# A change to a kernel

A Trainium2 kernel in Tile. Each change is traced through the code before it is run; then its result is given, and at the end why.

## The inputs

From the reference program:

~~~python
D_MODEL = 1024
BATCH = 1
SEQ = 2048
DEPTH = 1
D_MIX = D_MODEL
HEAD_DIM = 64
D_HYENA = D_MIX // 2
D_FOURIER = D_MIX - D_HYENA
N_HYENA_HEADS = D_HYENA // HEAD_DIM
N_FOURIER_GROUPS = D_FOURIER // HEAD_DIM
N_MIX_HEADS = N_HYENA_HEADS + N_FOURIER_GROUPS
D_IN_PROJ = 3 * D_HYENA + D_FOURIER
SHORT_CONV = 3
FILTER_EMB = 33
FILTER_BANDS = (FILTER_EMB - 1) // 2
FILTER_ORDER = 64
N_INNER_MLPS = 2
DECAY_FAST_PCT = 0.3
DECAY_SLOW_PCT = 1.5
DECAY_TARGET = 1e-2
N_GROUPS = 4
EXPERTS_PER_GROUP = 8
N_EXPERTS = N_GROUPS * EXPERTS_PER_GROUP
TOP_K = 2
D_EXPERT = D_MODEL // 2
MOE_BLOCK = 128
EPS = 1e-6
kernel_name = "hyena_fnet_hier_moe_block"
_drawn_inputs = setup_inputs
def setup_inputs(seed: int = 0) -> dict:
    key = jax.random.key(seed)
    ks = jax.random.split(key, 24)
    f32 = jnp.float32
    n = lambda k, shape, s: (jax.random.normal(k, shape, f32) * s)
    return {
        'x': n(ks[0], (BATCH, SEQ, D_MODEL), 1.0),
        'norm1_g': 1.0 + n(ks[1], (DEPTH, D_MODEL), 0.02),
        'w_in': n(ks[2], (DEPTH, D_MODEL, D_IN_PROJ), D_MODEL ** -0.5),
        'conv_w': n(ks[3], (DEPTH, SHORT_CONV, 3 * D_HYENA), SHORT_CONV ** -0.5),
        'conv_b': n(ks[4], (DEPTH, 3 * D_HYENA), 0.02),
        'f_w_in': n(ks[5], (DEPTH, FILTER_EMB, FILTER_ORDER), FILTER_EMB ** -0.5),
        'f_b_in': n(ks[6], (DEPTH, FILTER_ORDER), 0.1),
        'f_w_mid': n(ks[7], (DEPTH, N_INNER_MLPS, FILTER_ORDER, FILTER_ORDER), FILTER_ORDER ** -0.5),
        'f_b_mid': n(ks[8], (DEPTH, N_INNER_MLPS, FILTER_ORDER), 0.1),
        'f_freq': 1.0 + n(ks[9], (DEPTH, N_INNER_MLPS + 1, FILTER_ORDER), 0.1),
        'f_w_out': n(ks[10], (DEPTH, FILTER_ORDER, 2 * D_HYENA), FILTER_ORDER ** -0.5),
        'f_bias': n(ks[11], (DEPTH, D_HYENA), 1.0),
        'mix_g': 1.0 + n(ks[12], (DEPTH, D_MIX), 0.02),
        'w_out': n(ks[13], (DEPTH, D_MIX, D_MODEL), D_MIX ** -0.5),
        'norm2_g': 1.0 + n(ks[14], (DEPTH, D_MODEL), 0.02),
        'w_group': n(ks[15], (DEPTH, D_MODEL, N_GROUPS), D_MODEL ** -0.5),
        'b_group': n(ks[16], (DEPTH, N_GROUPS), 0.01),
        'w_router': n(ks[17], (DEPTH, N_GROUPS, D_MODEL, EXPERTS_PER_GROUP), D_MODEL ** -0.5),
        'b_router': n(ks[18], (DEPTH, N_GROUPS, EXPERTS_PER_GROUP), 0.01),
        'w_gate': n(ks[19], (DEPTH, N_EXPERTS, D_MODEL, D_EXPERT), D_MODEL ** -0.5),
        'w_up': n(ks[20], (DEPTH, N_EXPERTS, D_MODEL, D_EXPERT), D_MODEL ** -0.5),
        'w_down': n(ks[21], (DEPTH, N_EXPERTS, D_EXPERT, D_MODEL), D_EXPERT ** -0.5),
        'final_g': 1.0 + n(ks[22], (D_MODEL,), 0.02),
    }
def setup_inputs(seed=0):
    import zlib
    import numpy as np
    out = dict(_drawn_inputs(seed))
    spreads = {}
    factors = {'f_b_in': 4.553,
     'f_b_mid': 4.09,
     'f_freq': 4.988,
     'b_group': 8.0,
     'b_router': 4.119,
     'final_g': 2.823}
    for name, (base, spread) in spreads.items():
        noise = np.random.default_rng([zlib.crc32(name.encode()), seed]).standard_normal(out[name].shape)
        drawn = base * np.exp(spread * noise) if base else spread * noise
        out[name] = jnp.asarray(drawn.astype(out[name].dtype))
    for name, factor in factors.items():
        out[name] = (out[name] * factor).astype(out[name].dtype)
    return out
~~~

## The kernel

This version passes the check below. Parts that the changes do not touch are left out, as marked.

~~~python
import math
from contextlib import ExitStack
import numpy as np
import concourse.bass as bass
import concourse.tile as tile
from concourse import mybir
from concourse.masks import make_identity
F32 = mybir.dt.float32
F32R = mybir.dt.float32r
BF = mybir.dt.bfloat16
I32 = mybir.dt.int32
AF = mybir.ActivationFunctionType
ALU = mybir.AluOpType
AX = mybir.AxisListType
PSUM = bass.MemoryType.PSUM
DRAM = bass.MemoryType.DRAM
P = 128
L = 2048
D = 1024
DH = 512
NT = L // P
EPS = 1e-6
NE = 32
CAP = 160
DE = 512
DX = D + 16
MAXB = 64
NRAW = 16
NHL = 9
LOAD_AHEAD = 20
OVG = 4
OVD = 2
SKEW = (2, 3, 4)
GROUPS = {3: 4, 7: 4, 11: 4, 15: 4}
CUT_AHEAD = 6
MAGIC = 12582912.0
TWO_PI_A = 6.28125
TWO_PI_B = float(np.float32(2 * math.pi - 6.28125))
def _r11(x):
    u = np.ascontiguousarray(x, np.float32).view(np.uint32)
    return ((u + np.uint32(0x7FF) + ((u >> np.uint32(12)) & np.uint32(1))) & np.uint32(0xFFFFF000)).view(np.float32)
def _split(c):
    hi = _r11(c)
    return hi, _r11(c - hi.astype(np.float64))
def fft_tables(T):
    N = 2 * L
    r = np.arange(32)
    def first(n):
        ph = 2 * np.pi * ((n[..., None] * r) % N) / N
        w = np.stack([np.cos(ph), -np.sin(ph)], axis=-1)
        w[..., 0, 0] = 1.0
        w[..., 0, 1] = 1.0 - 2.0 * ((n // 64) % 2)
        return w.reshape(*n.shape, 64)
    g, m, a = np.arange(16), np.arange(4), np.arange(32)
    w = first(64 * a[None, :, None] + 16 * m[None, None, :] + g[:, None, None])
# ... lines 56 to 91 left out
def tables():
# ... lines 93 to 98 left out
    T = {"c_z": np.ascontiguousarray(z.T.astype(f))}
# ... lines 100 to 132 left out
    T["c_row"] = np.concatenate([np.arange(4, 0, -1), np.arange(8, 0, -1), 4096.0 * np.arange(NE), np.arange(P),
                                 np.tile(np.arange(P, CAP), 4)]).astype(f)
# ... lines 135 to 138 left out
def build(tc, I, out, dbg=None, upto=99):
    nc = tc.nc
    dbg = dbg or {}
    V, A, T, G, S = nc.vector, nc.scalar, nc.tensor, nc.gpsimd, nc.sync
    es = ExitStack()
    with es:
        dr = es.enter_context(tc.tile_pool(name="dr", bufs=1, space=DRAM))
        cp = es.enter_context(tc.tile_pool(name="cp", bufs=1))
        zT = dr.tile([L, DH], F32, name="zT")
        x0T = dr.tile([L, DH], F32, name="x0T")
        vS = dr.tile([4, P, L], F32, name="vS")
        YK = dr.tile([2 * L, DH], F32, name="YK")
        YZ = dr.tile([2 * L, DH], F32, name="YZ")
        Wp = dr.tile([4, P, 8, P], F32, name="Wp")
        RS = dr.tile([L + 1, DH], F32, name="RS")
        X2 = dr.tile([L + CAP, D], F32, name="X2")
        XR = dr.tile([L, DX], F32, name="XR")
        TAB = dr.tile([MAXB, 4], I32, name="TAB")
        ident = cp.tile([P, P], F32, name="ident")
        make_identity(nc, ident)
        ones = cp.tile([P, 1], F32, name="ones")
        G.memset(ones, 1.0)
        vecs = cp.tile([P, 72], F32, name="vecs")
        invS = cp.tile([P, 4], F32, name="invS")
        xws = cp.tile([P, 4, 4], F32, name="xws")
        def rsq(dst, src, scale, pool, n, tag):
            v = pool.tile([P, n], F32, tag=tag + "v", bufs=2, name=tag + "v")
            r = pool.tile([P, n], F32, tag=tag + "r", bufs=2, name=tag + "r")
            V.tensor_scalar(v, src, scale, EPS, op0=ALU.mult, op1=ALU.add)
            A.activation(r, v, AF.Sqrt)
            V.reciprocal(r, r)
            if n == 1:
                V.tensor_scalar(v, v, r, r, op0=ALU.mult, op1=ALU.mult)
            else:
                V.tensor_tensor(v, v, r, op=ALU.mult)
                V.tensor_tensor(v, v, r, op=ALU.mult)
            V.tensor_scalar(v, v, -0.5, 1.5, op0=ALU.mult, op1=ALU.add)
            V.tensor_tensor(dst, r, v, op=ALU.mult)
        tw = cp.tile([P, NT, 2, 2], F32, name="tw")
        code = cp.tile([P, NT, 2], F32, name="code")
        gia = cp.tile([P, NE], I32, name="gia")
        gib = cp.tile([P, NE], I32, name="gib")
        sia = cp.tile([P, NE], I32, name="sia")
        sib = cp.tile([P, NE], I32, name="sib")
        wsl = cp.tile([P, 2, NE], F32, name="wsl")
        nblk = cp.tile([1, 1], I32, name="nblk")
        cnt = cp.tile([P, NE], F32, name="cnt")
        cpt = cp.tile([P, 5], F32, name="cpt")
        rE = cp.tile([P, NE], F32, name="rE")
        ZD = dr.tile([2 * L, DH], F32, name="ZD")
        XF = dr.tile([L, D], F32, name="XF")
        with ExitStack() as e1, ExitStack() as e2:
            hp = e1.enter_context(tc.tile_pool(name="hp", bufs=1, side="right"))
            wp = e1.enter_context(tc.tile_pool(name="wp", bufs=1, side="right"))
            eb = e1.enter_context(ExitStack())
            ps = eb.enter_context(tc.tile_pool(name="ps1", bufs=1, space=PSUM))
            hhi = [hp.tile([P, 8, 512], F32R, name=f"hhi{q}") for q in range(4)]
            hlo = [hp.tile([P, 8, 512], F32R, name=f"hlo{q}") for q in range(4)]
            def psm(n="mm"):
                return ps.tile([P, 512], F32, tag="mm", bufs=3, name="psm")
            def pst():
                return ps.tile([P, 4, P], F32, tag="tr", bufs=3, name="pst")
            def psk():
                return ps.tile([P, 512], F32, tag="kg", bufs=2, name="psk")
            def psx():
                return psk()
# ... lines 205 to 207 left out
            def load_w(src):
                wr = wp.tile([P, 8, P], F32, tag="wraw", bufs=1, name="wr")
                S.dma_start(wr, src)
                wt = wp.tile([P, 2, 8, P], F32R, tag="whl", bufs=2, name="wt")
                cutg(wt[:, 0], wt[:, 1], wr)
                return wt
            def cutg(hi, lo, w):
                for d in range(8):
                    A.activation(hi[:, d, :], w[:, d, :], AF.Copy, scale=g1[:, d:d + 1])
                    V.scalar_tensor_tensor(lo[:, d, :], w[:, d, :], g1[:, d:d + 1], hi[:, d, :],
                                           op0=ALU.mult, op1=ALU.subtract)
            def win(c):
                return load_w(I["w_in"][0, :, P * c:P * c + P].rearrange("(k p) f -> p k f", p=P))
            pc = eb.enter_context(tc.tile_pool(name="pc", bufs=1))
            zero = pc.tile([P, 256], F32, name="zero")
            G.memset(zero, 0.0)
            def piece(wt, q):
                pm = psm()
                n = 0
                for d in range(8):
                    for a, b in ((0, hhi), (0, hlo), (1, hhi)):
                        T.matmul(pm, wt[:, a, d, :], b[q][:, d, :], start=n == 0, stop=n == 23)
                        n += 1
                return pm
            def conv(c, wvec, sink):
# ... lines 233 to 237 left out
                def fin(q, u):
                    cv = pc.tile([P, 512], F32, tag="cv", bufs=3, name="cv")
                    A.activation(cv, u[:, 1:513], AF.Identity, scale=wvec(1), bias=wvec(3))
                    V.scalar_tensor_tensor(cv, u[:, 0:512], wvec(0), cv, op0=ALU.mult, op1=ALU.add)
                    V.scalar_tensor_tensor(cv, u[:, 2:514], wvec(2), cv, op0=ALU.mult, op1=ALU.add)
                    sink(q, cv)
                def step(q):
                    pm = piece(wt, q)
                    while due:
                        due.pop(0)()
                    u = us[q] = pc.tile([P, 514], F32, tag="u", bufs=4, name="u")
                    A.copy(u[:, 1:513], pm)
                    if q == 0:
                        G.memset(u[:, 0:1], 0.0)
                    else:
                        prev = us.pop(q - 1)
                        G.tensor_copy(u[:, 0:1], prev[:, 512:513])
                        G.tensor_copy(prev[:, 513:514], u[:, 1:2])
                        fin(q - 1, prev)
                    if q == 3:
                        G.memset(u[:, 513:514], 0.0)
                        fin(3, us.pop(3))
                return step
            due = []
            def to_rows(src, dst):
                def f():
                    pt = pst()
                    for k in range(4):
                        T.transpose(pt[:, k, :], src[:, P * k:P * k + P], ident)
                    ts_ = pc.tile([P, 4, P], F32, tag="ts", bufs=2, name="ts_")
                    A.copy(ts_, pt)
                    A.dma_start(dst.rearrange("(i p) c -> p i c", p=P), ts_)
                due.append(f)
            vec3 = vecs[:, 0:48].rearrange("p (k c) -> p k c", c=12)
            def sinks(c):
                def wvec(k):
                    return vec3[:, k, c:c + 1]
                def vsink(q, cv):
                    S.dma_start(vS[c - 8, :, 512 * q:512 * q + 512], cv)
                def xsink(q, cv):
                    vv = pc.tile([P, 512], F32, tag="vv", bufs=2, name="vv")
                    S.dma_start(vv, vS[c - 4, :, 512 * q:512 * q + 512])
                    V.tensor_tensor(vv, cv, vv, op=ALU.mult)
                    to_rows(vv, zT[512 * q:512 * q + 512, P * (c - 4):P * (c - 3)])
                return wvec, vsink if c >= 8 else xsink
            with tc.tile_pool(name="pa", bufs=1) as pa:
                rows = pa.tile([72, P], F32, name="rows")
# ... lines 285 to 289 left out
                def h1(q):
                    xts = []
                    for o in range(4):
                        ss = pa.tile([P, 1], F32, tag="ss", bufs=4, name="ss")
                        rs = pa.tile([P, 1], F32, tag="rs", bufs=4, name="rs")
                        i = 4 * q + o
                        xt = pa.tile([P, D], F32, tag="x", bufs=8, name="xt")
# ... lines 297 to 302 left out
                    return xts
                def h2(q, xts):
                    for o, (xt, _) in enumerate(xts):
                        for h in range(2):
                            pt = pst()
                            for d in range(4):
                                T.transpose(pt[:, d, :], xt[:, P * (4 * h + d):P * (4 * h + d) + P], ident)
                            A.copy(hhi[q][:, 4 * h:4 * h + 4, P * o:P * o + P], pt)
                            V.tensor_tensor(hlo[q][:, 4 * h:4 * h + 4, P * o:P * o + P], pt,
                                            hhi[q][:, 4 * h:4 * h + 4, P * o:P * o + P], op=ALU.subtract)
# ... lines 313 to 329 left out
            pb_ = eb.enter_context(tc.tile_pool(name="pb", bufs=1, reuse_waits="tile"))
            dm = pb_.tile([P, P], F32, tag="dm", name="dm")
            S.dma_start(dm, I["c_dft"])
            def wprime(g):
                if True:
                    c0 = 3 * DH + P * g
                    for h in range(2):
                        wr = pb_.tile([P, 4, P], F32, tag="de", bufs=2, name="wr")
# ... lines 338 to 341 left out
                        wt = pb_.tile([P, 512], F32, tag="kt", bufs=2, name="wt")
# ... lines 343 to 346 left out
                        wo = pb_.tile([P, 4, P], F32, tag="yk", bufs=2, name="wo")
                        A.copy(wo, pt)
                        A.dma_start(Wp[g, :, 4 * h:4 * h + 4], wo)
            KS = {}
            def kset():
                wf = pb_.tile([P, 2, DH], F32, tag="wf", name="wf")
                G.memset(wf, 0.0)
                for w in range(2):
                    S.dma_start(wf[64 * w:64 * w + 64, w, :], I["f_w_out"][0][:, DH * w:DH * w + DH])
                acc = pb_.tile([P, DH], F32, name="acc")
                G.memset(acc, 0.0)
                KS.update(wf=wf, acc=acc)
            def ktaps(q):
# ... lines 360 to 363 left out
                kt = pb_.tile([P, DH], F32, tag="kt", bufs=2, name="kt")
                de = pb_.tile([P, DH], F32, tag="de", bufs=2, name="de")
                S.dma_start(de, I["c_decay"][q])
                V.tensor_tensor(kt, pk, de, op=ALU.mult)
                ab = pb_.tile([P, DH], F32, tag="ab", bufs=1, name="ab")
# ... lines 369 to 371 left out
            def kfirst(q, kt):
                w = pb_.tile([P, P], F32, tag="wk", bufs=2, name="wk")
                S.dma_start(w, I["c_wk"][q])
                py = psk()
                T.matmul(py, w, kt, start=True, stop=True)
                yk = pb_.tile([P, DH], F32, tag="yk", bufs=2, name="yk")
                A.copy(yk, py)
                A.dma_start(YK.rearrange("(i q) d -> q i d", q=32)[q], yk)
            def ksum(kt):
                px = psx()
                for s in range(4):
                    T.matmul(px[:, s:s + 1], KS["acc"][:, P * s:P * s + P], ones, start=True, stop=True)
                V.reciprocal(invS, px[:, 0:4])
                px = psx()
                T.matmul(px[0:1, :], ones, KS["acc"], start=True, stop=True)
                fb = pb_.tile([1, DH], F32, tag="fb", name="fb")
                S.dma_start(fb, I["f_bias"][0:1, :])
                V.tensor_tensor(fb, px[0:1, :], fb, op=ALU.mult)
                V.tensor_tensor(kt[0:1, :], kt[0:1, :], fb, op=ALU.add)
            def ufirst(g):
                z = pb_.tile([P, DH], F32, tag="kt", bufs=2, name="z")
                S.dma_start(z, zT.rearrange("(i g) c -> g i c", g=16)[g])
                w = pb_.tile([P, 256], F32, tag="wk", bufs=2, name="wu")
                S.dma_start(w, I["c_wu"][g])
                for h in range(2):
                    py = psk()
                    T.matmul(py, w[:, P * h:P * h + P], z, start=True, stop=True)
                    yz = pb_.tile([P, DH], F32, tag="yk", bufs=2, name="yz")
                    A.copy(yz, py)
                    A.dma_start(YZ.rearrange("(h q g) c -> h g q c", h=2, g=16)[h, g], yz)
            fw1 = pb_.tile([33, 64], F32, name="fw1")
            fwm = pb_.tile([P, 2, 64], F32, name="fwm")
            fbv = pb_.tile([P, 3], F32, name="fbv")
            ffv = pb_.tile([P, 3], F32, name="ffv")
            fl = pb_.tile([P, 1024], F32, tag="wf", name="fl")
            def feats(l):
                for c in range(2):
                    cs = slice(512 * c, 512 * c + 512)
                    ag = pb_.tile([P, 512], F32, tag="kt", bufs=2, name="ag")
                    kk = pb_.tile([P, 512], F32, tag="de", bufs=2, name="kk")
                    pm = psk()
                    for h in range(2):
                        o = slice(64 * h, 64 * h + 64)
                        if l == 0:
                            zt, src = pb_.tile([33, 512], F32, tag="yk", bufs=2, name="zt"), zts[c, h]
# ... lines 417 to 442 left out
            feat = pb_.tile([P, L], F32, name="feat")
            def spread():
                for h in range(2):
                    V.tensor_copy(feat[0:64, 1024 * h:1024 * h + 1024], fl[64 * h:64 * h + 64, :])
                V.memset(feat[64:128, 0:1], 0.0)
                V.tensor_copy(feat[64:128, 1:1024], fl[64:128, 1023:0:-1])
                V.tensor_copy(feat[64:128, 1024:1025], fl[64:128, 0:1])
                V.tensor_copy(feat[64:128, 1025:2048], fl[0:64, 1023:0:-1])
# ... lines 451 to 479 left out
                def x0sink(q, cv, s=s):
                    to_rows(cv, x0T[512 * q:512 * q + 512, P * s:P * s + P])
# ... lines 482 to 491 left out
            fp = e2.enter_context(tc.tile_pool(name="fp", bufs=1, reuse_waits="tile"))
            ps = e2.enter_context(tc.tile_pool(name="ps2", bufs=1, space=PSUM, reuse_waits="tile"))
            sgn = fp.tile([P, 5], F32, name="sgn")
            S.dma_start(sgn, I["c_p"])
            su = fp.tile([P, 2, 2, 192], F32R, name="su")
            sk = fp.tile([P, 2, 2, 256], F32R, name="sk")
            si = fp.tile([P, 2, 2, P], F32R, name="si")
            for x, n in ((su, "c_su"), (sk, "c_sk"), (si, "c_si")):
                G.dma_start(x, I[n].rearrange("x p h c -> p x h c"))
            def spectrum_in(src, n, e):
                y = fp.tile([P, DH], F32, tag="yraw", bufs=3, name="y")
                S.dma_start(y, src[P * n:P * n + P, :])
                yh = fp.tile([P, DH], F32R, tag="yh", bufs=3, name="yh")
                yl = fp.tile([P, DH], F32R, tag="yl", bufs=3, name="yl")
                A.copy(yh, y)
                e.tensor_tensor(yl, y, yh, op=ALU.subtract)
                return yh, yl
            def prod(o, w, xh, xl):
                for n, (a, b) in enumerate(((0, xh), (0, xl), (1, xh))):
                    T.matmul(o, w(a), b, start=n == 0, stop=n == 2)
            def residue(n):
# ... lines 513 to 515 left out
                kp = ps.tile([P, 2, DH], F32, tag="K", bufs=1, name="kp")
                up = ps.tile([P, 2, DH], F32, tag="U", bufs=1, name="up")
# ... lines 518 to 521 left out
                ks = fp.tile([P, 2, DH], F32, tag="ks", bufs=1, name="ks")
                A.copy(ks, kp)
                t1 = fp.tile([P, DH], F32, tag="t1", bufs=2, name="t1")
                t2 = fp.tile([P, DH], F32, tag="t2", bufs=1, name="t2")
# ... lines 526 to 528 left out
                ph = fp.tile([P, DH], F32R, tag="ph", bufs=2, name="ph")
                pl = fp.tile([P, DH], F32R, tag="pl", bufs=2, name="pl")
                A.copy(ph, t1)
                V.tensor_tensor(pl, t1, ph, op=ALU.subtract)
                zp = ps.tile([P, DH], F32, tag="Z", bufs=2, name="zp")
                prod(zp, lambda a: si[:, r, a, :], ph, pl)
                zs = fp.tile([P, DH], F32, tag="zs", bufs=2, name="zs")
# ... lines 536 to 538 left out
            def j0(i, h):
                return res < min(NT * h + i + 3, 29)
# ... lines 541 to 543 left out
            for h in range(2):
                wh = wp.tile([P, 8, 256], F32R, tag="whl", bufs=2, name="wh")
                wl = wp.tile([P, 8, 256], F32R, tag="whl", bufs=2, name="wl")
                for g in range(2):
                    wr = wp.tile([P, 8, P], F32, tag="wraw", bufs=1, name="wr")
                    S.dma_start(wr, Wp[2 * h + g])
                    cutg(wh[:, :, P * g:P * g + P], wl[:, :, P * g:P * g + P], wr)
                for i in range(NT):
                    q, o = divmod(i, 4)
                    pm = ps.tile([P, 256], F32, tag="mm", bufs=2, name="pm")
# ... lines 554 to 558 left out
                    rt = fp.tile([P, 256], F32, tag="rt", bufs=2, name="rt")
# ... lines 560 to 585 left out
        def load(n):
            e, m, c = seq[n]
            w = mw.tile([P, 1024], F32, tag="wr", bufs=NRAW, name="w")
            src = I[names[m]][0, e]
            if m < 2:
                S.dma_start(w.rearrange("p (k f) -> p k f", k=2),
                            src[256 * c:256 * c + 256, :].rearrange("(k p) f -> p k f", p=P))
            else:
                S.dma_start(w, src[P * c:P * c + P, :])
            raws[n] = w
        xg_ = {}
        def gather(e):
            xg = mw.tile([P, DX], F32, tag="xg", bufs=2, name="xg")
            xo = mw.tile([32, DX], F32, tag="xo", bufs=2, name="xo")
            G.indirect_dma_start(xg, None, XR, bass.IndirectOffsetOnAxis(ap=gia[:, e:e + 1], axis=0))
            G.indirect_dma_start(xo, None, XR, bass.IndirectOffsetOnAxis(ap=gib[0:32, e:e + 1], axis=0))
            xg_[e] = (xg, xo)
        with ExitStack() as e3:
            gp = e3.enter_context(tc.tile_pool(name="gp", bufs=1, reuse_waits="tile"))
            ps = e3.enter_context(tc.tile_pool(name="ps3", bufs=1, space=PSUM, reuse_waits="tile"))
            def pst():
                return ps.tile([P, 4, P], F32, tag="tr", bufs=2, name="pst")
            def ps1(tag):
                return ps.tile([P, 512], F32, tag="EO", bufs=2, name="ps" + tag)
            def wout(pool, c, wh, wl, k):
                wr = pool.tile([P, D], F32, tag="wor", bufs=2, name="wr")
                S.dma_start(wr, I["c_wout"][P * c:P * c + P, :])
                g = vecs[:, 48 + c:49 + c]
                A.activation(wh[:, k, :], wr, AF.Copy, scale=g)
                V.scalar_tensor_tensor(wl[:, k, :], wr, g, wh[:, k, :], op0=ALU.mult, op1=ALU.subtract)
            def headnorm(pool, y, n=P):
                sq = pool.tile([P, 8, 64], F32, tag="sq", bufs=1, name="sq")
                ss = pool.tile([P, 8], F32, tag="hss", bufs=2, name="hss")
                rs = pool.tile([P, 8], F32, tag="hrs", bufs=2, name="hrs")
                if n < P:
                    V.memset(ss, 1.0)
                A.activation(sq[:n], y, AF.Square)
                V.tensor_reduce(ss[:n], sq[:n], axis=AX.X, op=ALU.add)
                rsq(rs, ss, 1.0 / 64, pool, 8, "h")
                V.tensor_tensor(y, y, rs[:n].unsqueeze(2).to_broadcast([n, 8, 64]), op=ALU.mult)
            def split_T(pool, y, rev=False):
                pt = pst()
                for c in range(4):
                    T.transpose(pt[:, c, :], y[:, P * c:P * c + P], ident)
                yh = pool.tile([P, 4, P], F32R, tag="yTh", bufs=3, name="yTh")
                yl = pool.tile([P, 4, P], F32R, tag="yTl", bufs=3, name="yTl")
                oh = yh[:, :, ::-1] if rev else yh
                ol = yl[:, :, ::-1] if rev else yl
                A.copy(oh, pt)
                V.tensor_tensor(ol, pt, oh, op=ALU.subtract)
                return yh, yl
            def mix(yh, yl, wh, wl, h):
                pd = ps.tile([P, 512], F32, tag="D", bufs=4, name="psd")
                n = 0
                for c in range(4):
                    for a, b in ((yh, wh), (yh, wl), (yl, wh)):
                        T.matmul(pd, a[:, c, :], b[:, c, 512 * h:512 * h + 512], start=n == 0, stop=n == 11)
                        n += 1
                return pd
            lg = gp.tile([P, NT, 36], F32, name="lg")
            wq = e3.enter_context(tc.tile_pool(name="wq", bufs=1, reuse_waits="tile"))
            whh = wq.tile([P, 4, D], F32R, name="whh")
            whl = wq.tile([P, 4, D], F32R, name="whl")
            dq = e3.enter_context(tc.tile_pool(name="dq", bufs=1, reuse_waits="tile"))
            def rows(t, o):
                return t.rearrange("(i g) d -> g i d", g=NT)[o]
            def d1(o):
                xo = dq.tile([P, DH], F32, tag="xo", bufs=3, name="xo")
                S.dma_start(xo, rows(x0T, o))
                zd = dq.tile([P, 2, DH], F32, tag="zd", bufs=2, name="zd")
                for v in range(2):
                    S.dma_start(zd[64 * v:64 * v + 64], ZD.rearrange("(c g v m) d -> g v c m d", g=16, v=2, m=2)[o, v])
                wi = dq.tile([P, 2, P], F32, tag="wi", bufs=2, name="wi")
# ... lines 659 to 662 left out
                y = dq.tile([P, 8, 64], F32, tag="y", bufs=4, name="y")
# ... lines 664 to 667 left out
            with tc.tile_pool(name="fo", bufs=1, side="right", reuse_waits="tile") as fo:
                wfh = fo.tile([P, 4, D], F32R, name="wfh")
                wfl = fo.tile([P, 4, D], F32R, name="wfl")
                for c in range(4):
                    wout(fo, 4 + c, wfh, wfl, c)
                abh = fo.tile([P, 2, 4, 512], F32R, name="abh")
                abl = fo.tile([P, 2, 4, 512], F32R, name="abl")
                alt = fo.tile([P, 4], F32, name="alt")
                S.dma_start(alt, I["c_alt"])
                altr = fo.tile([1, P], F32, name="altr")
                S.dma_start(altr, I["c_altr"])
                mif = fo.tile([P, 8], F32, name="mif")
                S.dma_start(mif, I["c_mirror"])
                mir = fo.tile([P, 8], I32, name="mir")
                V.tensor_copy(mir, mif)
                def v4(x):
                    return x.rearrange("p (g c) -> p g c", g=4)
                h5 = [fo.tile([1, 512], F32, tag="rr%d" % k, bufs=1, name="h5") for k in range(2)]
                S.dma_start(h5[0], RS[512:513, :])
                S.dma_start(h5[1], RS[1536:1537, :])
                mid = fo.tile([1, 512], F32, name="mid")
                V.tensor_tensor(v4(mid[:, 0:264]), v4(h5[0])[:, :, 0:66], v4(h5[1])[:, :, 0:66], op=ALU.add)
                V.tensor_tensor(v4(mid[:, 264:512]), v4(h5[0])[:, :, 66:128], v4(h5[1])[:, :, 66:128], op=ALU.subtract)
                def pseo():
                    return ps.tile([P, 512], F32, tag="EO", bufs=2, name="pseo")
                pn = pseo()
                for t in range(4):
                    if t % 2:
                        rx = [fo.tile([P, 2, 512], F32, tag="xt", bufs=2, name="rx") for _ in range(2)]
                        rr = [rx[k // 2][:, k % 2] for k in range(4)]
                    else:
                        rr = [fo.tile([P, 512], F32, tag="rr%d" % k, bufs=1, name="rr%d" % k) for k in range(4)]
# ... lines 700 to 703 left out
                    pq = fo.tile([P, 2, 512], F32, tag="pq", bufs=1, name="pq")
# ... lines 705 to 708 left out
                    fd = fo.tile([P, 2, 512], F32, tag="fd", bufs=1, name="fd")
# ... lines 710 to 717 left out
                ynq = fo.tile([1, 8, 64], F32, name="ynq")
# ... lines 719 to 722 left out
                def bins(n):
                    par = n // 4
                    cs = fo.tile([P, 2, 2, 4, P], F32R, tag="cs", bufs=2, name="cs")
                    G.dma_start(cs, I["c_ldft"][n])
                    pe = pseo()
                    for c, sl in ((0, slice(0, 264)), (1, slice(264, 512))):
                        seq = [(h, x, t) for t in range(4) for h, x in ((0, abh), (0, abl), (1, abh))]
                        for k, (h, x, t) in enumerate(seq):
                            T.matmul(pe[:, sl], cs[:, c, h, t, :], x[:, par, t, sl], start=k == 0, stop=c != par and k == 11)
                        if c == par:
                            T.matmul(pe[:, sl], altr, mid[:, sl], start=False, stop=True)
                    return pe
                def heads(n, pe):
                    osb = fo.tile([P, 8, 31], F32, tag="osb", bufs=1, name="osb")
                    A.copy(osb, pe[:, 264:512].rearrange("p (g m) -> p g m", g=8))
                    e8 = pe[:, 0:264].rearrange("p (g m) -> p g m", g=8)
                    ya = fo.tile([P, 8, 64], F32, tag="ya", bufs=2, name="ya")
                    yb = fo.tile([P, 8, 64], F32, tag="yb", bufs=2, name="yb")
# ... lines 741 to 750 left out
                def outs(n, yT):
                    par, j = divmod(n, 4)
                    for x in range(2):
                        pds = [mix(*yT[x], wfh, wfl, h) for h in range(2)]
                        xt = fo.tile([P, D], F32, tag="xt", bufs=2, name="xt")
# ... lines 756 to 781 left out
            mw = e6.enter_context(tc.tile_pool(name="mw", bufs=1, side="right", reuse_waits="tile"))
            with tc.tile_pool(name="pd", bufs=1, reuse_waits="tile") as pd_:
                wr_ = pd_.tile([P, 8, 36], F32, name="wr_")
# ... lines 785 to 788 left out
                br = pd_.tile([P, 36], F32, name="br")
                S.dma_start(br[:, 0:4], I["b_group"][0].partition_broadcast(P))
                S.dma_start(br[:, 4:36], I["b_router"][0].rearrange("g e -> (g e)").partition_broadcast(P))
                t5 = gp.tile([P, NT, 2, 5], BF, name="t5")
                tok = pd_.tile([P, 3, NT], F32, name="tok")
# ... lines 794 to 798 left out
                crow = gp.tile([P, 44 + 2 * P], F32, name="crow")
                S.dma_start(crow, I["c_row"].partition_broadcast(P))
                r4, r8 = crow[:, 0:4], crow[:, 4:12]
                slots = gp.tile([P, 2 * P], BF, name="slots")
# ... lines 803 to 805 left out
                trf = pd_.tile([P, P], F32, name="trf")
                S.dma_start(trf, I["c_tri"])
                tri = gp.tile([P, P], BF, name="tri")
                V.tensor_copy(tri, trf)
                onem = gp.tile([P, P], BF, name="onem")
                G.memset(onem, 1.0)
                acc = gp.tile([P, NT + 1, NE], BF, name="acc")
                G.memset(acc[:, 0, :], 0.0)
                lst = gp.tile([P, 2, 5, NE], F32, name="lst")
                G.memset(lst, 0.0)
                def route(o0, n):
                    def tl(shape, tag, dt=F32):
                        return pd_.tile([P, n, *shape], dt, tag="r" + tag, bufs=1, name="r" + tag)
                    def first(src, w, rev, tag):
                        mx = tl([1], tag + "m")
                        hot = tl([w], tag)
                        V.tensor_reduce(mx, src, axis=AX.X, op=ALU.max)
                        V.tensor_tensor(hot, src, mx.to_broadcast([P, n, w]), op=ALU.is_equal)
                        V.tensor_tensor(hot, hot, rev.unsqueeze(1).to_broadcast([P, n, w]), op=ALU.mult)
                        m2 = tl([1], tag + "n")
                        V.tensor_reduce(m2, hot, axis=AX.X, op=ALU.max)
                        V.tensor_tensor(hot, hot, m2.to_broadcast([P, n, w]), op=ALU.is_equal)
                        return mx, hot
# ... lines 829 to 879 left out
                    for j, k in jk:
                        q = pd_.tile([P, 2 * P], BF, tag="rq", bufs=12, name="rq")
# ... lines 882 to 892 left out
                    if o0 + n == NT:
# ... lines 894 to 897 left out
                        for u, x in enumerate((sia, sib)):
                            fr = pd_.tile([P, NE], F32, tag="fr", bufs=2, name="fr")
# ... lines 900 to 909 left out
                def d2(o, yT):
                    xf = pd_.tile([P, DX], F32, tag="xf", bufs=4, name="xf")
# ... lines 912 to 917 left out
                    ss = pd_.tile([P, 1], F32, tag="ss", bufs=2, name="ss")
                    jk = pd_.tile([P, D], F32, tag="jk", bufs=1, name="jk")
# ... lines 920 to 923 left out
                def d3(o, xf):
                    hT = pd_.tile([P, 8, P], F32, tag="hT", bufs=2, name="hT")
# ... lines 926 to 955 left out
            if "x2" in dbg:
                S.dma_start(dbg["x2"], X2[0:L])
                S.dma_start(dbg["lg"], lg)
        if upto <= 3:
            return
        with ExitStack() as e4:
            mp = e4.enter_context(tc.tile_pool(name="mp", bufs=1, reuse_waits="tile"))
            ps = e4.enter_context(tc.tile_pool(name="ps4", bufs=1, space=PSUM, reuse_waits="tile"))
            def cut(n):
                h = mp.tile([P, 1024], F32R, tag="wh", bufs=NHL, name="h")
                l = mp.tile([P, 1024], F32R, tag="wl", bufs=NHL, name="l")
                A.copy(h, raws[n])
                V.tensor_tensor(l, raws[n], h, op=ALU.subtract)
                hl[n] = (h, l)
            done = [NRAW, 0, 0]
            def take():
                n = done[2]
                done[2] += 1
                while done[0] < min(len(seq), n + 1 + LOAD_AHEAD):
                    load(done[0])
                    done[0] += 1
                while done[1] < min(len(seq), n + 1 + CUT_AHEAD):
                    cut(done[1])
                    done[1] += 1
                return hl.pop(n), raws.pop(n)
            def pstr():
                return ps.tile([P, 512], F32, tag="tr", bufs=2, name="pstr")
            g2b = mp.tile([P, D], F32, name="g2b")
            S.dma_start(g2b, I["norm2_g"][0].partition_broadcast(P))
            X4 = X2.rearrange("t (q c) -> (t q) c", q=4)
            xT, ss_, sT = {}, {}, {}
            def table():
                ct = mp.tile([P, 6, NE], F32, name="ct")
                cti = mp.tile([P, NE], I32, name="cti")
                V.tensor_scalar(ct[:, 0], cnt, -float(CAP), 0.0, op0=ALU.add, op1=ALU.max)
                V.tensor_scalar(cti, ct[:, 0], 127.0, None, op0=ALU.add)
                V.tensor_scalar(cti, cti, 7, None, op0=ALU.logical_shift_right)
                V.tensor_copy(ct[:, 1], cti)
                cur, nxt = 1, 2
                for k in (1, 2, 4, 8, 16):
                    V.tensor_copy(ct[:, nxt, 0:k], ct[:, cur, 0:k])
                    V.tensor_tensor(ct[:, nxt, k:], ct[:, cur, k:], ct[:, cur, :NE - k], op=ALU.add)
                    cur, nxt = nxt, 3 - nxt if cur != 3 else nxt
                    nxt = 1 if cur == 2 else 2
                cum = ct[:, cur]
                V.tensor_copy(nblk, cum[0:1, NE - 1:NE])
                tb = mp.tile([P, 8], F32, name="tb")
                V.tensor_tensor(ct[:, 3], cum, cpt[:, 0:1].to_broadcast([P, NE]), op=ALU.is_le)
                V.tensor_reduce(tb[:, 0:1], ct[:, 3], axis=AX.X, op=ALU.add)
                V.tensor_tensor(ct[:, 4], ct[:, 3], cum, op=ALU.mult)
                V.tensor_reduce(tb[:, 1:2], ct[:, 4], axis=AX.X, op=ALU.max)
                V.tensor_tensor(tb[:, 1:2], cpt[:, 0:1], tb[:, 1:2], op=ALU.subtract)
                V.tensor_scalar(tb[:, 1:2], tb[:, 1:2], 128.0, None, op0=ALU.mult)
                V.tensor_scalar(tb[:, 0:1], tb[:, 0:1], float(NE - 1), None, op0=ALU.min)
                V.tensor_scalar(tb[:, 1:2], tb[:, 1:2], float(CAP), None, op0=ALU.add)
                V.scalar_tensor_tensor(tb[:, 1:2], tb[:, 0:1], 4096.0, tb[:, 1:2], op0=ALU.mult, op1=ALU.add)
                tbi = mp.tile([P, 4], I32, name="tbi")
                V.memset(tbi, 0)
                V.tensor_copy(tbi[:, 0:2], tb[:, 0:2])
                S.dma_start(TAB, tbi[0:MAXB])
            def norm(e):
                for x, n in zip(xg_[e], (P, 32)):
                    V.scalar_tensor_tensor(x[:, 0:D], x[:, 0:D], x[:, D:D + 1], g2b[:n], op0=ALU.mult, op1=ALU.mult)
            def turn(e):
                xg, xo = xg_.pop(e)
                xh = mp.tile([P, 8, P], F32R, tag="xh", bufs=2, name="xh")
                xl = mp.tile([P, 8, P], F32R, tag="xl", bufs=2, name="xl")
                xot = mp.tile([P, 8, 32], F32, tag="xot", bufs=2, name="xot")
# ... lines 1024 to 1034 left out
            def gate_up(e):
                xh, xl, xot = xT.pop(e)
                pa = ps.tile([P, 2, 512], F32, tag="au", bufs=1, name="pa")
                po = ps.tile([P, 512], F32, tag="po", bufs=2, name="po")
# ... lines 1039 to 1057 left out
                so = mp.tile([64, 256], F32, tag="so", bufs=1, name="so")
                sa = mp.tile([64, 512], F32, tag="sa", bufs=1, name="sa")
                s = mp.tile([P, 512], F32, tag="s", bufs=2, name="s")
# ... lines 1061 to 1067 left out
            def turn_s(e):
                s, so = ss_.pop(e)
                sh = mp.tile([P, 4, P], F32R, tag="sh", bufs=2, name="sh")
                sl = mp.tile([P, 4, P], F32R, tag="sl", bufs=2, name="sl")
                sot = mp.tile([P, P], F32, tag="sot", bufs=2, name="sot")
# ... lines 1073 to 1082 left out
            def down(e, mid):
                sh, sl, sot = sT.pop(e)
                py = ps.tile([P, 2, 512], F32, tag="y", bufs=1, name="py")
                po2 = ps.tile([P, 512], F32, tag="po", bufs=2, name="po2")
# ... lines 1087 to 1103 left out
                yt = mp.tile([P, D], F32, tag="yt", bufs=2, name="yt")
                A.activation(yt, py.rearrange("p a b -> p (a b)"), AF.Copy, scale=wsl[:, 0, e:e + 1])
                yo = mp.tile([P, 256], F32, tag="yo", bufs=2, name="yo")
# ... lines 1107 to 1109 left out
            def between(e):
                if e < NE:
                    turn_s(e)
                if e + 1 < NE:
                    turn(e + 1)
                if e + 2 < NE:
                    norm(e + 2)
                if e + 3 < NE:
                    gather(e + 3)
# ... lines 1119 to 1122 left out
            for e in range(NE + 1):
                if e < NE:
                    gate_up(e)
                if e:
                    down(e - 1, lambda e=e: between(e))
                else:
                    between(0)
                if e == 1:
                    table()
        e6.close()
        with ExitStack() as e5:
            lp = e5.enter_context(tc.tile_pool(name="lp", bufs=1))
            ps = e5.enter_context(tc.tile_pool(name="ps5", bufs=1, space=PSUM))
            slots = lp.tile([P, P], F32, name="slots")
            S.dma_start(slots, I["c_row"][44:44 + P].partition_broadcast(P))
            g2b = lp.tile([P, D], F32, name="g2b")
            S.dma_start(g2b, I["norm2_g"][0].partition_broadcast(P))
            nb = nc.values_load(nblk[0:1, 0:1], min_val=0, max_val=MAXB)
            with tc.For_i(0, nb, 1) as i:
                tbl = lp.tile([P, 4], I32, name="tbl")
                S.dma_start(tbl, TAB[bass.ds(i, 1), :].partition_broadcast(P).rearrange("p a b -> p (a b)"))
                ev = nc.values_load(tbl[0:1, 0:1], min_val=0, max_val=NE - 1)
                bf = lp.tile([P, 1], F32, name="bf")
                V.tensor_copy(bf, tbl[:, 1:2])
                cd = lp.tile([P, NT, 2], F32, name="cd")
                V.tensor_scalar(cd, code, bf, None, op0=ALU.subtract)
                pv = ps.tile([P, 512], F32, tag="tr", name="pv")
                for o in range(NT):
                    for k in range(2):
                        q = lp.tile([P, P], F32, tag="q", bufs=2, name="q")
                        V.tensor_scalar(q, slots, cd[:, o, k:k + 1], None, op0=ALU.is_equal)
                        T.matmul(pv[:, 0:2], q, tw[:, o, k, :], start=o == 0 and k == 0, stop=o == NT - 1 and k == 1)
                vf = lp.tile([P, 2], F32, name="vf")
                V.tensor_copy(vf, pv[:, 0:2])
                gi = lp.tile([P, 1], I32, name="gi")
                V.tensor_scalar(gi, vf[:, 0:1], -1.0, 0.0, op0=ALU.add, op1=ALU.max)
                fr = lp.tile([P, 1], F32, name="fr")
                V.tensor_scalar(fr, vf[:, 0:1], 0.0, cpt[:, 1:2], op0=ALU.is_equal, op1=ALU.mult)
                di = lp.tile([P, 1], I32, name="di")
                V.scalar_tensor_tensor(di, vf[:, 0:1], -1.0, fr, op0=ALU.add, op1=ALU.add)
                xg = lp.tile([P, DX], F32, name="xg")
# ... lines 1164 to 1166 left out
                for n, w in enumerate(("w_gate", "w_up", "w_down")):
                    f = I[w].shape[3]
                    wt = lp.tile([P, 4096], F32, tag="w%d" % n, name="wt")
# ... lines 1170 to 1172 left out
                xt = lp.tile([P, 8, P], F32, name="xt")
                for h in range(2):
                    pt = ps.tile([P, 4, P], F32, tag="tr", name="pt")
# ... lines 1176 to 1178 left out
                pa = ps.tile([P, 2, 512], F32, tag="au", name="pa")
                for n in range(2):
                    for d in range(8):
                        T.matmul(pa[:, n, :], xt[:, d, :], ws[n][:, 512 * d:512 * d + 512], start=d == 0, stop=d == 7)
                s = lp.tile([P, 512], F32, name="s")
                A.activation(s, pa[:, 0, :], AF.Silu)
                V.tensor_tensor(s, s, pa[:, 1, :], op=ALU.mult)
                st = lp.tile([P, 4, P], F32, name="st")
                pt = ps.tile([P, 4, P], F32, tag="tr", name="pt")
# ... lines 1188 to 1190 left out
                py = ps.tile([P, 2, 512], F32, tag="y", name="py")
# ... lines 1192 to 1195 left out
                yt = lp.tile([P, D], F32, name="yt")
                A.activation(yt, py.rearrange("p a b -> p (a b)"), AF.Copy, scale=vf[:, 1:2])
                G.indirect_dma_start(X2, bass.IndirectOffsetOnAxis(ap=di, axis=0), yt, None, compute_op=ALU.add)
        with tc.tile_pool(name="oq", bufs=1) as oq:
            fgb = oq.tile([P, D], F32, name="fgb")
            S.dma_start(fgb, I["final_g"].partition_broadcast(P))
            for o in range(NT):
                xt = oq.tile([P, D], F32, tag="xt", bufs=NT, name="xt")
                S.dma_start(xt, X2[P * o:P * o + P, :])
                jk = oq.tile([P, D], F32, tag="jk", name="jk")
                ss = oq.tile([P, 1], F32, tag="ss", bufs=3, name="ss")
                rs = oq.tile([P, 1], F32, tag="rs", bufs=3, name="rs")
                A.activation(jk, xt, AF.Square, accum_out=ss)
                rsq(rs, ss, 1.0 / D, oq, 1, "q")
                V.scalar_tensor_tensor(xt, xt, rs, fgb, op0=ALU.mult, op1=ALU.mult)
                A.dma_start(out[0, P * o:P * o + P, :], xt)
INS = ["x", "norm1_g", "w_in", "conv_w", "conv_b", "f_w_in", "f_b_in", "f_w_mid", "f_b_mid", "f_freq", "f_w_out",
       "f_bias", "mix_g", "w_out", "norm2_g", "w_group", "b_group", "w_router", "b_router", "w_gate", "w_up",
       "w_down", "final_g"]
def perm():
    m = np.arange(D)
    for g in range(8):
        o = DH + 64 * g
        m[o + 33:o + 64] = o + 64 - np.arange(1, 32)
    return m
def arrays(inputs):
    a = {k: np.ascontiguousarray(np.asarray(inputs[k])) for k in INS}
    a.update(tables())
    m = perm()
    a["c_mixg"] = np.ascontiguousarray(a.pop("mix_g")[0][m])
    a["c_wout"] = np.ascontiguousarray(a.pop("w_out")[0][m])
    return a
def kernel(**inputs):
    import concourse.bacc as bacc
    from concourse.bass_utils import run_bass_kernel_spmd
    nc = bacc.Bacc("TRN2", target_bir_lowering=False, num_devices=1)
    arr = arrays(inputs)
    I = {k: nc.dram_tensor("in_" + k, v.shape, mybir.dt.from_np(v.dtype), kind="ExternalInput").ap() for k, v in arr.items()}
    out = nc.dram_tensor("out_y", (1, L, D), F32, kind="ExternalOutput").ap()
    with tile.TileContext(nc) as tc:
        build(tc, I, out)
    r = run_bass_kernel_spmd(nc, [{"in_" + k: v for k, v in arr.items()}], core_ids=[0])
    return r.results[0]["out_y"]
~~~

## The check

Each version is built for the chip and then run in the instruction-level simulator with its race detector on. The run must end, and the outputs must be finite and agree with the reference within bounds. A version can fail by a data race, a semaphore race, a deadlock, NaN or inf, wrong values, a read of memory that it has not written, or a refusal by the build. The simulator fills memory that was never written with NaN and refuses most reads of bytes that still belong to an earlier tile. Tile gives a tile its slot at its first write; tiles of one tag take their slots in the order in which the code first writes them, while other ready work may be reordered; a deadlock over slots is found when the kernel is built. The race detector takes semaphore waits and drains, with what follows from them, as order. Queue order serves between TensorE's matmuls and transposes, except in the row-tile case below; on another engine it does not order a compute instruction's write after an earlier compute instruction's read, whatever the distance. It also counts as data races, when nothing orders them, two engines on one PSUM bank and 32-partition quadrant, reads included; two matmuls from different row tiles of one tiling mode into one bank and quadrant; and two Pool instructions in which different Q7 cores both read or both write the same 16 partitions, the cores being counted from each operand's start partition. A wait on an engine's compute instruction covers its earlier compute instructions. Most reads of SBUF or PSUM bytes last written under another tensor's name are refused, padding included.

## Change 1, to the kernel above

~~~diff
--- before.py
+++ after.py
@@ -26,13 +26,14 @@
 DX = D + 16
 MAXB = 64
 NRAW = 16
-NHL = 9
+NHL = 8
 LOAD_AHEAD = 20
 OVG = 4
 OVD = 2
 SKEW = (2, 3, 4)
 GROUPS = {3: 4, 7: 4, 11: 4, 15: 4}
 CUT_AHEAD = 6
+LAST = 3
 MAGIC = 12582912.0
 TWO_PI_A = 6.28125
 TWO_PI_B = float(np.float32(2 * math.pi - 6.28125))
@@ -971,6 +972,8 @@
             def take():
                 n = done[2]
                 done[2] += 1
+                if ends:
+                    ends.pop(0)()
                 while done[0] < min(len(seq), n + 1 + LOAD_AHEAD):
                     load(done[0])
                     done[0] += 1
@@ -984,6 +987,52 @@
             S.dma_start(g2b, I["norm2_g"][0].partition_broadcast(P))
             X4 = X2.rearrange("t (q c) -> (t q) c", q=4)
             xT, ss_, sT = {}, {}, {}
+            ends = []
+            fgb = mp.tile([P, D], F32, name="fgb")
+            S.dma_start(fgb, I["final_g"].partition_broadcast(P))
+            xts, fss = {}, {}
+            def square(x, ss):
+                jk = mp.tile([P, D], F32, tag="jk", name="jk")
+                A.activation(jk[:x.shape[0]], x, AF.Square, accum_out=ss)
+            def bulk():
+                groups = [(0, 5), (5, 5), (10, 6)]
+                of = {o: g for g in groups for o in range(g[0], g[0] + g[1])}
+                scales = []
+                def read(o):
+                    xts[o] = mw.tile([P, D], F32, tag="wr", bufs=NRAW, name="xt")
+                    S.dma_start(xts[o], X2[P * o:P * o + P, :])
+                def sq(o):
+                    g, n = of[o]
+                    if o == g:
+                        fss[g] = mp.tile([P, n], F32, tag="fss%d" % g, name="fss"), mp.tile([P, n], F32, tag="frs%d" % g, name="frs")
+                    square(xts[o], fss[g][0][:, o - g:o - g + 1])
+                    if o == g + n - 1:
+                        rsq(fss[g][1], fss[g][0], 1.0 / D, mp, n, "q%d" % n)
+                        scales.extend(range(g, g + n))
+                def scale(o):
+                    g, n = of[o]
+                    x = xts.pop(o)
+                    V.scalar_tensor_tensor(x, x, fss[g][1][:, o - g:o - g + 1], fgb, op0=ALU.mult, op1=ALU.mult)
+                    S.dma_start(out[0, P * o:P * o + P, :], x)
+                def step(k):
+                    if k < NT:
+                        read(k)
+                    if 0 <= k - 5 < NT:
+                        sq(k - 5)
+                    if scales:
+                        scale(scales.pop(0))
+                    if k == 27:
+                        while scales:
+                            scale(scales.pop(0))
+                return [lambda k=k: step(k) for k in range(28)]
+            def again(x, n, rows):
+                G.indirect_dma_start(x[:n, 0:D], None, X2, bass.IndirectOffsetOnAxis(ap=rows, axis=0))
+                ss = mp.tile([P, 1], F32, tag="ass", bufs=2, name="ass")
+                rs = mp.tile([P, 1], F32, tag="ars", bufs=2, name="ars")
+                square(x[:n, 0:D], ss[:n])
+                rsq(rs, ss, 1.0 / D, mp, 1, "qa")
+                V.scalar_tensor_tensor(x[:n, 0:D], x[:n, 0:D], rs[:n], fgb[:n], op0=ALU.mult, op1=ALU.mult)
+                G.indirect_dma_start(out[0], bass.IndirectOffsetOnAxis(ap=rows, axis=0), x[:n, 0:D], None)
             def table():
                 ct = mp.tile([P, 6, NE], F32, name="ct")
                 cti = mp.tile([P, NE], I32, name="cti")
@@ -1129,6 +1178,18 @@
                     between(0)
                 if e == 1:
                     table()
+                if e == NE - LAST:
+                    ends.extend(bulk())
+            while ends:
+                ends.pop(0)()
+            for e in range(NE - LAST, NE):
+                x = mw.tile([P, DX], F32, tag="xg", bufs=2, name="xa")
+                again(x, P, gia[:, e:e + 1])
+            ia = mp.tile([P, 1], I32, name="ia")
+            for k in range(LAST):
+                V.tensor_copy(ia[32 * k:32 * k + 32], gib[32 * k:32 * k + 32, NE - LAST + k:NE - LAST + k + 1])
+            x = mw.tile([P, DX], F32, tag="xg", bufs=2, name="xa")
+            again(x, 32 * LAST, ia[0:32 * LAST])
         e6.close()
         with ExitStack() as e5:
             lp = e5.enter_context(tc.tile_pool(name="lp", bufs=1))
@@ -1137,6 +1198,8 @@
             S.dma_start(slots, I["c_row"][44:44 + P].partition_broadcast(P))
             g2b = lp.tile([P, D], F32, name="g2b")
             S.dma_start(g2b, I["norm2_g"][0].partition_broadcast(P))
+            fgb = lp.tile([P, D], F32, name="fgb")
+            S.dma_start(fgb, I["final_g"].partition_broadcast(P))
             nb = nc.values_load(nblk[0:1, 0:1], min_val=0, max_val=MAXB)
             with tc.For_i(0, nb, 1) as i:
                 tbl = lp.tile([P, 4], I32, name="tbl")
@@ -1196,19 +1259,14 @@
                 yt = lp.tile([P, D], F32, name="yt")
                 A.activation(yt, py.rearrange("p a b -> p (a b)"), AF.Copy, scale=vf[:, 1:2])
                 G.indirect_dma_start(X2, bass.IndirectOffsetOnAxis(ap=di, axis=0), yt, None, compute_op=ALU.add)
-        with tc.tile_pool(name="oq", bufs=1) as oq:
-            fgb = oq.tile([P, D], F32, name="fgb")
-            S.dma_start(fgb, I["final_g"].partition_broadcast(P))
-            for o in range(NT):
-                xt = oq.tile([P, D], F32, tag="xt", bufs=NT, name="xt")
-                S.dma_start(xt, X2[P * o:P * o + P, :])
-                jk = oq.tile([P, D], F32, tag="jk", name="jk")
-                ss = oq.tile([P, 1], F32, tag="ss", bufs=3, name="ss")
-                rs = oq.tile([P, 1], F32, tag="rs", bufs=3, name="rs")
-                A.activation(jk, xt, AF.Square, accum_out=ss)
-                rsq(rs, ss, 1.0 / D, oq, 1, "q")
-                V.scalar_tensor_tensor(xt, xt, rs, fgb, op0=ALU.mult, op1=ALU.mult)
-                A.dma_start(out[0, P * o:P * o + P, :], xt)
+                xe = lp.tile([P, D], F32, name="xe")
+                G.indirect_dma_start(xe, None, X2, bass.IndirectOffsetOnAxis(ap=gi, axis=0))
+                ss = lp.tile([P, 1], F32, name="ss")
+                rs = lp.tile([P, 1], F32, name="rs")
+                A.activation(yt, xe, AF.Square, accum_out=ss)
+                rsq(rs, ss, 1.0 / D, lp, 1, "q")
+                V.scalar_tensor_tensor(xe, xe, rs, fgb, op0=ALU.mult, op1=ALU.mult)
+                G.indirect_dma_start(out[0], bass.IndirectOffsetOnAxis(ap=gi, axis=0), xe, None)
 INS = ["x", "norm1_g", "w_in", "conv_w", "conv_b", "f_w_in", "f_b_in", "f_w_mid", "f_b_mid", "f_freq", "f_w_out",
        "f_bias", "mix_g", "w_out", "norm2_g", "w_group", "b_group", "w_router", "b_router", "w_gate", "w_up",
        "w_down", "final_g"]
~~~

### Trace

1. The diff, hunk by hunk.
 - Constants: `NHL` goes 9 to 8 (tags "wh" and "wl", 4 KiB per slot); `LAST = 3` is new.
 - `take()`: pops one closure from `ends` before its loads.
 - New helpers: `fgb` and `jk` in `mp`; `bulk()` reads X2 into tag "wr" of `mw`, squares, scales and stores to `out`; `again()` gathers X2 rows, normalises and scatters to `out`. Tags "fss*", "frs*", "ass", "ars" and the `rsq` tags "q5", "q6", "qa" are new.
 - Expert loop: `ends` is filled at e == 29, drained after the loop, then four `again` calls on tag "xg", with a new index tile `ia`.
 - Overflow loop: `fgb`, then a gather, norm and scatter of the touched rows at the end of each trip.
 - The `oq` block is removed.

2. Space. `NHL` gives back 2 × 4 KiB in `mp`. `fgb` and `jk` each take 1024 × 4 bytes = 4 KiB. What remains is [P,1] to [P,6] tiles, well under 2 KiB. The growth is small, and the total cannot be formed because pool contents are partly left out.

3. Does `NHL = 8` close a cycle? `take(n)` cuts through n+6, so chunks n to n+6 make 7 live pairs, and cut(n+6) wants the slot of n-2. The matmuls of chunk n-2 need only its own cut. The bodies of `gate_up` and `down` are partly left out, but nothing printed makes an earlier chunk's matmul wait on a later cut. No cycle is seen.

4. When do the bulk steps run? `seq` has chunk counts of 4 gate, 4 up and 4 down per expert, if taken once each. At the end of e = 29 there have been 30 × 8 + 29 × 4 = 356 takes, leaving 28, which is the number of steps in `range(28)`. The leftover loop covers any difference.
 - Step 0: read(0).
 - Step 5: read(5), sq(0).
 - Step 9: sq(4) completes group (0,5); `rsq`, then scale(0).
 - Step 20: sq(15) completes the last group.
 - Step 27: the remaining scales are drained.

5. Does tag "wr" deadlock? Loads have reached 376 before take 356. Steps 0 to 7 allocate xt0, w376, xt1, w377 and so on to w383, 16 tiles. Step 8's read(8) may need xt0's slot, freed after scale(0) in step 9. scale(0) needs sq(0..4), which need xt0 to xt4 only, all read earlier. A tile gets its slot at its first write and other ready work may go ahead, so the store of xt0 can precede read(8) on the sync queue. There is no weight load after w383 to be held behind it. No cycle.

6. Are the bulk values stale? The reads follow down(28)'s scatter in the code, so experts 0 to 28 are in. Reads that come before down 29, 30 or 31 in the code lack that expert. The rows those experts touch are rewritten by `again`, and blocks beyond CAP are rewritten in the For_i. Indices of empty slots may repeat a valid row, but then the same current row is normalised again. The computation of `gia` is partly left out; the passing code gathers XR with it, which has L rows, the height of `out[0]`.

7. Can writes of `out` race? The bulk store runs from `S`, the rewrite from `G.indirect_dma_start(out[0], ...)`. The Trainium skill says DMAs on shared engines are not ordered, so a completion wait must exist. Tile generates the semaphores from access history. Whether it treats an external output like a DRAM tile is not shown here. This remains a possibility only.

8. The index tile. `V.tensor_copy(ia[32 * k:32 * k + 32], gib[32 * k:32 * k + 32, ...])` runs for k = 0, 1, 2: experts 29, 30, 31 at partitions 0-31, 32-63, 64-95. `gib` is [P, NE], and `c_row` tiles `np.arange(P, CAP)` four times, which suggests each quadrant has the same overflow list; the filling lines are left out. `ia[0:96]` is written before it is read, and input and output start in the same quadrant.

9. `again` with n = 128, e = 29. The gather fills `x[:128, 0:D]`. `square(x, ss[:128])` uses `jk[:128]` and writes all of `ss`. `rsq(rs, ss, ...)` reads `ss` on 128 partitions, and `rs` is written on 128. All bytes are covered. e = 30 and e = 31 behave the same.

10. `again` with n = 32 * LAST = 96. The gather writes `x[0:96, 0:D]` and the later operations on `x` keep to `[:n]`. `square(x[:n, 0:D], ss[:n])` has `accum_out=ss` on partitions 0-95 only. Next comes `rsq(rs, ss, 1.0 / D, mp, 1, "qa")`, with `ss` passed whole. Inside, `v = pool.tile([P, n], ...)` is [128, 1] and `V.tensor_scalar(v, src, scale, EPS, ...)` reads `src` on all 128 partitions. Who writes `ss[96:128]`?

11. Lines that could write it: `ss = mp.tile([P, 1], F32, tag="ass", bufs=2, name="ass")` allocates without writing; there is no memset in `again`, and the `accum_out` stops at partition 95. Tag "ass" has 2 slots and this is its fourth tile, so it sits in a slot of an earlier "ass" tile, and partitions 96-127 still hold that tile's sums. `headnorm` in the same kernel has the same shape of call with n < P and does `V.memset(ss, 1.0)` first; `again` has no such line. That only `rs[:n]` is used afterwards does not remove the read in `rsq`. So 32 partitions of bytes belonging to an earlier tile are read, on every schedule.

12. The overflow loop. `xe`, `ss` and `rs` are written on all 128 partitions before being read, and `yt` is reused as the activation's output after the scatter reads it. The gather from X2 follows the accumulate on X2, with Tile's dependency within the trip. The wait that the removed `oq` reads carried on X2 is carried by the gathers instead.

13. Weighing. The X2 ordering and the slots close. The `out` rewrite depends on tracking of an external tensor and is only possible. The read of `ss[96:128]` in the last `again` is certain, whatever the order, and it comes before any final comparison. The forecast is a refusal of that read of another tile's data.

Verdict before the run: it reads memory that it has not written, or goes out of bounds (chance of passing: 5 in 100).

### Result

The version read memory that it had not written, or went out of bounds.

~~~text
RuntimeError: Attempt to read data for sbuf tensor ass_18351 (id: 3221) accessed memory that's potentially conflicting with
  - ass_18307 (line 1030, 
~~~

## Trying a fix

Steps 10 and 11 found it: `ass_18351` is the 96-row call's `ss`, and `ass_18307`, given with line 1030 before the message is cut, is an earlier `ss` under its rows 96-127. A repair can write those rows before `rsq`, as `headnorm` does.

~~~diff
--- before.py
+++ after.py
@@ -1030,4 +1030,6 @@
                 ss = mp.tile([P, 1], F32, tag="ass", bufs=2, name="ass")
                 rs = mp.tile([P, 1], F32, tag="ars", bufs=2, name="ars")
+                if n < P:
+                    V.memset(ss, 1.0)
                 square(x[:n, 0:D], ss[:n])
                 rsq(rs, ss, 1.0 / D, mp, 1, "qa")
~~~

The memset gives all 128 rows of `ss` a value under its own name; the square then replaces rows 0-95, and Tile orders the two writes. No tile or space is added. `fss` and the overflow loop's `ss` are written in full, so they need nothing. What could still show is a fault hidden until now: the order of the rewrites of `out`, or the left-out filling of `gib` beyond row 31. Both seem less likely than a pass. Chance of passing: 78 in 100.

The patched version passed the check.

The run confirms that the read of unwritten rows is gone and that no second fault showed behind it; the patched version was not run on a chip. The patch cures the fault and gives up nothing of the change: one write to all of `ss` in the 96-row call, which alone fills the rows that `square` leaves out. Nothing that is used afterwards changes in value. The forecast's doubt about `gib` beyond row 31 rests on left-out lines. No other printed place needs mending.

## Why change 1 failed

The rule that decides the case is in the check's text: most reads of bytes that still belong to an earlier tile are refused, used or not. Before the change the final norm in `oq` squared full tiles, so `accum_out=ss` filled all 128 partitions.

A chip would likely be unharmed (not run). The Trainium skill's VectorE page states that each partition lane is independent, and only `rs[:n]` and `x[:n, 0:D]` are used afterwards.

The trace in hindsight. The forecast before the first run was right, and steps 10 and 11 decided it, with the `headnorm` memset as the contrasting line. One detail of step 4 is off: step 27 has nothing left to drain, since the last one, scale(15), already runs in step 25. Step 2 counts only `mp`: what remains is not all [P,1] to [P,6] tiles, since `lp` gains `fgb` and `xe`, 4 KiB each. Recounted: 356 takes by the end of e = 29 and 28 left of 384; 16 "wr" tiles through step 7; 7 live cut pairs against 8 slots. Step 4's count says "if taken once each" because the bodies of `gate_up` and `down` are partly left out; steps 3, 6 and 8 also lean on left-out lines. Step 7's open doubt, bulk stores against the later scatter into `out`, stands in code that the patched version keeps, and its simulator run reported no race. Its build, where a deadlock over slots would be found, settles the slot doubts of steps 3 and 5.

To carry over. When a helper written for full tiles is also called with fewer rows, compare the partitions each step writes with those the next step reads, especially where a slice such as `ss[:n]` is filled and the whole `ss` is passed on. Unused result lanes do not excuse the read in this check.
